# A change to a kernel

A Trainium2 kernel in Tile. Each change is traced through the code before it is run; then its result is given, and at the end why.

## The inputs

From the reference program:

~~~python
D_MODEL = 1024
BATCH = 1
SEQ = 1024
DEPTH = 1
CHUNK = 64
D_MIX = D_MODEL
SSD_WIDTH = D_MIX // 2
ATTN_WIDTH = D_MIX - SSD_WIDTH
SSD_HEAD_DIM = 64
SSD_HEADS = SSD_WIDTH // SSD_HEAD_DIM
SSD_GROUPS = 2
SSD_HPG = SSD_HEADS // SSD_GROUPS
SSD_STATE = 128
SSD_CONV = 4
SSD_CHUNK = CHUNK
XBC_DIM = SSD_WIDTH + 2 * SSD_GROUPS * SSD_STATE
ATTN_HEAD_DIM = 64
ATTN_HEADS = ATTN_WIDTH // ATTN_HEAD_DIM
LEFT_CHUNKS = 8
BAND = (LEFT_CHUNKS + 1) * CHUNK
MAX_REL = 128
N_REL = 2 * MAX_REL + 1
FFN_DIM = 2816
FFN_CONV = 3
ADA_DIM = 6 * D_MODEL
IN_SIZES = (SSD_WIDTH, XBC_DIM, SSD_HEADS, ATTN_WIDTH, ATTN_WIDTH, ATTN_WIDTH)
IN_DIM = sum(IN_SIZES)
IN_SPLITS = [int(v) for v in np.cumsum(IN_SIZES)[:-1]]
EPS = 1e-6
kernel_name = "hymba_ssd_chunkattn_convffn_adaln"
_drawn_inputs = setup_inputs
def setup_inputs(seed: int = 0) -> dict:
    key = jax.random.key(seed)
    ks = jax.random.split(key, 24)
    f32 = jnp.float32
    nrm = lambda k, shape, sc: jax.random.normal(k, shape, f32) * sc
    u = jax.random.uniform(ks[10], (DEPTH, SSD_HEADS), f32)
    dt0 = jnp.exp(u * (jnp.log(0.1) - jnp.log(0.001)) + jnp.log(0.001))
    return {
        "x": nrm(ks[0], (BATCH, SEQ, D_MODEL), 1.0),
        "c": nrm(ks[1], (BATCH, D_MODEL), 1.0),
        "norm_mix_w": 1.0 + nrm(ks[2], (DEPTH, D_MODEL), 0.05),
        "w_ada": nrm(ks[3], (DEPTH, D_MODEL, ADA_DIM), 0.02),
        "b_ada": nrm(ks[4], (DEPTH, ADA_DIM), 0.02),
        "w_in": nrm(ks[5], (DEPTH, D_MODEL, IN_DIM), D_MODEL ** -0.5),
        "ssd_conv_w": nrm(ks[6], (DEPTH, SSD_CONV, XBC_DIM), SSD_CONV ** -0.5),
        "ssd_conv_b": nrm(ks[7], (DEPTH, XBC_DIM), 0.02),
        "dt_bias": dt0 + jnp.log(-jnp.expm1(-dt0)),
        "a_log": jnp.log(jax.random.uniform(ks[8], (DEPTH, SSD_HEADS), f32, 1.0, 16.0)),
        "d_skip": 1.0 + nrm(ks[9], (DEPTH, SSD_HEADS), 0.1),
        "ssd_norm_w": 1.0 + nrm(ks[11], (DEPTH, SSD_WIDTH), 0.05),
        "rel_bias": nrm(ks[12], (DEPTH, ATTN_HEADS, N_REL), 0.5),
        "w_out": nrm(ks[13], (DEPTH, D_MIX, D_MODEL), D_MIX ** -0.5),
        "norm_ffn_w": 1.0 + nrm(ks[14], (DEPTH, D_MODEL), 0.05),
        "w_up": nrm(ks[15], (DEPTH, D_MODEL, 2 * FFN_DIM), D_MODEL ** -0.5),
        "ffn_conv_w": nrm(ks[16], (DEPTH, FFN_CONV, 2 * FFN_DIM), FFN_CONV ** -0.5),
        "w_down": nrm(ks[17], (DEPTH, FFN_DIM, D_MODEL), FFN_DIM ** -0.5),
        "final_norm_w": 1.0 + nrm(ks[18], (D_MODEL,), 0.05),
    }
def setup_inputs(seed=0):
    import zlib
    import numpy as np
    out = dict(_drawn_inputs(seed))
    spreads = {}
    factors = {'norm_mix_w': 3.016,
     'ssd_conv_b': 7.607,
     'd_skip': 27.256,
     'ssd_norm_w': 4.061,
     'rel_bias': 3.727,
     'norm_ffn_w': 2.862}
    for name, (base, spread) in spreads.items():
        noise = np.random.default_rng([zlib.crc32(name.encode()), seed]).standard_normal(out[name].shape)
        drawn = base * np.exp(spread * noise) if base else spread * noise
        out[name] = __import__('jax').numpy.asarray(drawn.astype(out[name].dtype))
    for name, factor in factors.items():
        out[name] = (out[name] * factor).astype(out[name].dtype)
    return out
~~~

## The kernel

This version passes the check below. Parts that the changes do not touch are left out, as marked.

~~~python
from contextlib import ExitStack
import numpy as np
import concourse.bass as bass
import concourse.tile as tile
from concourse import mybir
from concourse.masks import make_identity
from concourse._compat import with_exitstack
F32 = mybir.dt.float32
F32R = mybir.dt.float32r
AF = mybir.ActivationFunctionType
ALU = mybir.AluOpType
PSUM = bass.MemoryType.PSUM
P = 128
D = 1024
S = 1024
KT = D // P
NT = S // P
# ... lines 18 to 29 left out
B_ADA, NMIX, NFFN, SNW, SCW, SCB, FCW, DTB, ALOG, DSK = (
    0, 48, 56, 64, 68, 100, 108, 240, 248, 256)
NPK = 264
SH_M, SC_M, G_M, SH_F, SC_F, G_F = (8 * i for i in range(6))
def f32(ap):
    return ap.bitcast(F32)
class InOrder:
    def __init__(self, tc, eng):
        self.tc, self.eng, self.on, self.last = tc, eng, False, None
    def __getattr__(self, name):
        op = getattr(self.eng, name)
        if not self.on:
            return op
        def issue(*a, **k):
            with self.tc.issue_after(self.last) if self.last else ExitStack():
                i = op(*a, **k)
            self.last = i.ins
# ... lines 47 to 49 left out
def tile_block(ctx: ExitStack, tc: tile.TileContext, x, crep, pk, w_ada, w_first, w_ft, w_z,
               w_out, w_up, w_down, bias, fnw, out, dbg=None):
    nc = tc.nc
    V, A, T = (InOrder(tc, e) for e in (nc.vector, nc.scalar, nc.tensor))
# ... lines 54 to 57 left out
    def mm3(ps, lh, ll, rh, rl, start, stop, more=False):
        T.matmul(ps, lh, rh, start=start, stop=False, skip_group_check=more)
        T.matmul(ps, lh, rl, start=False, stop=False, skip_group_check=more)
        T.matmul(ps, ll, rh, start=False, stop=stop, skip_group_check=more)
    def split(hi, lo, src, ehi, elo, scale=None):
        if scale is not None:
            A.activation(hi, src, AF.Copy, scale=scale)
            V.scalar_tensor_tensor(lo, src, scale, f32(hi), op0=ALU.mult, op1=ALU.subtract)
            return
        i = A.activation(hi, src, AF.Copy) if ehi is A else ehi.tensor_copy(hi, src)
        return i, elo.tensor_tensor(lo, src, f32(hi), ALU.subtract)
    const = ctx.enter_context(tc.tile_pool(name="const", bufs=1))
    rw = ctx.enter_context(tc.tile_pool(name="rw", bufs=1, reuse_waits="tile"))
    es_l = ExitStack()
    wu = es_l.enter_context(tc.tile_pool(name="wu", bufs=2, reuse_waits="tile"))
    dram = ctx.enter_context(tc.tile_pool(name="dram", bufs=1, space=bass.MemoryType.DRAM))
    pkt = const.tile([P, 272], F32, name="pkt")[:, 0:NPK]
# ... lines 75 to 77 left out
    ident = const.tile([P, P], F32, name="ident")
# ... lines 79 to 95 left out
    nc.sync.dma_start(pkt, pk)
    make_identity(nc, ident)
# ... lines 98 to 102 left out
    def mod_col(ft, t, at=None):
        nc.sync.dma_start(t, w_ada[ft])
        with tc.issue_after(at) if at else ExitStack():
            V.tensor_tensor_reduce(out=t, in0=t, in1=rowa, scale=1.0, scalar=0.0,
                                   op0=ALU.mult, op1=ALU.add, accum_out=modc[:, ft:ft + 1])
    def row_of(cols, dst, psp, tag, bufs, ones, tmp):
        for hh in range(2):
            t = tmp()
            ps = psp.tile([P, 512], F32, tag=tag, bufs=bufs, name="rowps")
            V.tensor_tensor(t.rearrange("p (a b) -> p a b", a=4),
                            ident.unsqueeze(1).to_broadcast([P, 4, P]),
                            cols[:, 4 * hh:4 * hh + 4].unsqueeze(2).to_broadcast([P, 4, P]), ALU.mult)
            T.matmul(ps, ones, t, start=True, stop=True)
            A.activation(dst[hh], ps, AF.Copy)
    wls = []
    def wu_pair(src, hieng, loeng):
# ... lines 119 to 121 left out
        if not wls:
            wls.append(wu.tile([P, 2, 1024], F32R, tag="w2", bufs=1, name="wl"))
        wl = wls[0][:, rawc[0] % 2, :]
        split(wh, wl, t, hieng, loeng)
# ... lines 126 to 148 left out
    V.tensor_scalar(rowb, rowa, 0.5, None, op0=ALU.mult)
    A.activation(rowa, rowb, AF.Tanh)
    V.scalar_tensor_tensor(rowa, rowa, 1.0, rowb, op0=ALU.add, op1=ALU.mult)
# ... lines 152 to 155 left out
    def mod_scale(dst, sc, nw, kt, n=1):
        t = stat(n)
        V.tensor_tensor(t, modc[:, sc + kt:sc + kt + n], pkt[:, B_ADA + sc + kt:B_ADA + sc + kt + n],
                        ALU.add)
        V.scalar_tensor_tensor(dst[:, kt:kt + n], t, 1.0, pkt[:, nw + kt:nw + kt + n],
                               op0=ALU.add, op1=ALU.mult)
    def mod_shift(dst, sh, kt, n=1):
        V.tensor_tensor(dst[:, kt:kt + n], modc[:, sh + kt:sh + kt + n],
                        pkt[:, B_ADA + sh + kt:B_ADA + sh + kt + n], ALU.add)
    V.tensor_scalar(pkt[:, SCW:FCW], pkt[:, SCW:FCW], 0.5, None, op0=ALU.mult)
    V.tensor_scalar(pkt[:, SNW:SCW], pkt[:, SNW:SCW], 512.0 ** 0.5, None, op0=ALU.mult)
    qk = {}
    vv = vp.tile([P, NT, 2, 2, 2, 64], F32R, name="v")
# ... lines 169 to 171 left out
    def evac_qkv(p, which, hh, ps, tmp, tps):
        d = qk[p]
        c = slice(hh * 512, hh * 512 + 512)
        rows = ((slice(0, 64), slice(64, 128)), (slice(64, 128), slice(0, 64)))
        if which == 0:
            for q, (r, o) in zip(d["q"], rows):
                split(q[r, c], q[o, c], ps[r, :], A, V, scale=0.125)
        elif which == 1:
            for kh, kl, (r, o) in zip(d["kh"], d["kl"], rows):
                split(kh[r, c], kl[r, c], ps[r, :], A, V)
                for k in (kh, kl):
                    nc.sync.dma_start(f32(k[o, c]), f32(k[r, c]))
        else:
            A.activation(tmp, ps, AF.Copy)
            for j in range(4):
                T.transpose(tps[:, j * P:(j + 1) * P], tmp[:, j * P:(j + 1) * P], ident)
            b = slice(4 * hh, 4 * hh + 4)
            tv = tps.rearrange("p (a h b) -> p a h b", a=4, h=2)
            split(d["v"][:, b, :, 0, :], d["v"][:, b, :, 1, :], tv, A, V)
    def norm_to(xt, dst, ms):
        A.activation(dst, xt, AF.Square, scale=1.0 / 32.0, accum_out=ms)
    def h_block(tps, a, b, kt, hi, lo, tmp):
        A.activation(tmp, tps, AF.Identity, scale=a[:, kt:kt + 1], bias=b[:, kt:kt + 1])
# ... lines 195 to 203 left out
    for st in range(NT):
        xts.append(qk_tile(F32))
    for p in (0, 1):
        new_pair(p)
    for st in range(4):
# ... lines 209 to 214 left out
        V.tensor_scalar(xts[st], xts[st], r, None, op0=ALU.mult)
    for st in range(4):
        norm1(st)
    adw = wu.tile([P, 2, 1024], F32, tag="w2", bufs=1, name="adat2")
    def first_qk(acc, n, hh, kts):
        w = slice(n * P, (n + 1) * P)
        for kt in kts:
            mm3(c4(acc), wsh[:, kt, w], ws_lo(kt)[:, w], *ht(hh, kt), kt == 0, kt == KT - 1)
    def first_v(vps, hh, kts):
        for b, ps in enumerate(vps):
            for kt in kts:
                h = T.on
                T.on, T.last = True, T.last if h else None
# ... lines 228 to 230 left out
                T.on = h
    def evac_v(vps, hh):
        for b, ps in enumerate(vps):
            st = 4 * hh + 2 * b
            o = vv[:, st:st + 2].rearrange("p j q h s d -> p (j q h) s d")
            split(o[:, :, 0, :], o[:, :, 1, :], ps.rearrange("p j (a d) -> p (j a) d", d=64), A, V)
    for hh in range(2):
# ... lines 238 to 244 left out
        for kt in range(KT):
            if hh == 0:
# ... lines 247 to 252 left out
                split(wsh[:, kt, :], ws_lo(kt), t, A, V)
                for st in range(4, NT):
# ... lines 255 to 259 left out
            for j in range(4):
                T.transpose(tps[:, j * P:(j + 1) * P], xts[4 * hh + j][:, kt * P:(kt + 1) * P], ident)
# ... lines 262 to 268 left out
        T.on, T.last = True, None
        if hh == 0:
# ... lines 271 to 277 left out
            A.activation(k1, accs[3], AF.Copy)
# ... lines 279 to 283 left out
        T.on = False
# ... lines 285 to 289 left out
    ya = yp.tile([P, NT, 512], F32, tag="y", name="ya")
# ... lines 291 to 296 left out
    def tp_tile():
        return ps1.tile([P, 512], F32, tag="tp", bufs=2, name="tp")
    def attn_scores(p, i, bt):
# ... lines 300 to 304 left out
        st = [s_tile(), s_tile()]
        for h in range(2):
            for pi, (a, w) in enumerate(parts):
                for ti, kn in enumerate(("kh", "kl")):
                    T.matmul(st[h][:, 512 * pi:512 * pi + w], d["q"][h][:, i * P:(i + 1) * P],
                             d[kn][h][:, j0 * P + a:j0 * P + a + w], start=ti == 0, stop=ti == 1)
        res = []
        for h in range(2):
# ... lines 313 to 320 left out
            V.tensor_tensor_reduce(out=dst, in0=src, in1=bsl, scale=-1.0, scalar=3e38,
                                   op0=ALU.add, op1=ALU.min, accum_out=nm)
            pv_ = pt_[:, 0:n]
            A.activation(pv_, pv_, AF.Exp, scale=-1.0, bias=nm, accum_out=rs)
            rr = stat()
            last_v[:] = [V.reciprocal(rr, rs).ins]
            G.tensor_scalar(pv_, pv_, rr, None, op0=ALU.mult)
            res.append(pt_)
        return res
    def attn_pv(p, u, h, p0, p1):
# ... lines 331 to 334 left out
        for j in range(lo1, i0 + 1):
            blocks.append((j, 0, 256))
        blocks.append((i1, 128, 128))
        if lo0 < lo1:
            blocks.append((lo0, 0, 128))
# ... lines 340 to 342 left out
        while done < nb:
            bank, used = [], 0
            while done + len(bank) < nb and used + blocks[done + len(bank)][2] <= 512:
                b = blocks[done + len(bank)]
                bank.append((b, used))
                used += b[2]
            tps = tp_tile()
            for (j, c0, n), o in bank:
                if c0 == 0:
                    T.transpose(tps[:, o:o + P], p0[:, (j - lo0) * P:(j - lo0 + 1) * P], ident)
                if c0 + n == 256:
                    o1 = o + P - c0
                    T.transpose(tps[:, o1:o1 + P], p1[:, (j - lo1) * P:(j - lo1 + 1) * P], ident)
# ... lines 356 to 358 left out
            split(hi, lo, tps[:, 0:used], A, V)
            for bi, ((j, c0, n), o) in enumerate(bank):
                g = done + bi
                w = d["v"][:, j, h, :, :].rearrange("p a b -> p (a b)")
                T.matmul(pv[:, c0:c0 + n], w, hi[:, o:o + n], start=g == 0, stop=False)
                T.matmul(pv[:, c0:c0 + n], w, lo[:, o:o + n], start=False, stop=g == nb - 1)
            done += len(bank)
        r = slice(64 * h, 64 * h + 64)
        tl = ptp.tile([64, 256], F32, tag="tl", bufs=2, name="tl")
        A.activation(tl, pv[64:128, :], AF.Copy)
# ... lines 369 to 371 left out
    last_v, early = [], {}
    mtq, todo = [], [m + kt for m in (G_M, SC_F, SH_F, G_F) for kt in range(KT)]
    def attention(p, extra=()):
        extra = dict(extra)
        bt = []
        for h in range(2):
# ... lines 378 to 381 left out
            bt.append(t)
        for u in range(4):
# ... lines 384 to 387 left out
            if p == 3:
                if u < 2:
                    early[4 + 2 * u] = wu_pair(w_ft[4 + 2 * u], A, G)
# ... lines 391 to 394 left out
    def gemm_ft(wh, wl, outs):
        for hh in range(2):
            for kt in range(KT):
                w = slice(kt * P, (kt + 1) * P)
                mm3(c4(outs[hh]), wh[:, w], wl[:, w], *ht(hh, kt), kt == 0, kt == KT - 1)
    def gemm_part(p, which):
# ... lines 401 to 405 left out
        for hh in range(2):
            tmp = tps = None
            if which == 2:
                tmp, tps = p_tile()[:, 0:512], tp_tile()
            evac_qkv(p, which, hh, outs[hh], tmp, tps)
    def conv_silu(ft, dst, th2):
        wh, wl = early.pop(ft) if ft in early else wu_pair(w_ft[ft], A, G)
        ps = s_tile()
        gemm_ft(wh, wl, [ps[:, 0:512], ps[:, 512:1024]])
        w = [pkt[:, SCW + 4 * ft + j:SCW + 4 * ft + j + 1] for j in range(4)]
        A.activation(dst, ps, AF.Identity, scale=w[3], bias=pkt[:, SCB + ft:SCB + ft + 1])
# ... lines 417 to 419 left out
        for hh in range(2):
            c = slice(hh * 512, hh * 512 + 512)
            th = th2()
            A.activation(th, dst[:, c], AF.Tanh)
            last = V.scalar_tensor_tensor(dst[:, c], th, 1.0, dst[:, c], op0=ALU.add, op1=ALU.mult)
        return last.ins
# ... lines 426 to 430 left out
            gemm_part(p + 1, w)
    mtq += [qk_tile(F32) for _ in range(6)][2:]
    attention(3)
    es_at.close()
    xsp = es_y.enter_context(tc.tile_pool(name="xsp", bufs=1, side="right", reuse_waits="tile"))
    xs = xsp.tile([P, NT, 512], F32, name="xs")
    x1 = (ya, xs)
    es_b = ExitStack()
    bcx = es_b.enter_context(tc.tile_pool(name="bcx", bufs=1, side="right", reuse_waits="tile"))
    bt_ = [bcx.tile([P, S], F32, name=f"bt{g}") for g in range(2)]
    ct_ = [bcx.tile([P, S], F32, name=f"ct{g}") for g in range(2)]
    thp = es_b.enter_context(tc.tile_pool(name="thp", bufs=1, side="right", reuse_waits="tile"))
    def th512():
        return thp.tile([P, 512], F32, tag="th", bufs=2, name="th")
    bcp = es_b.enter_context(tc.tile_pool(name="bcp", bufs=1, side="right", reuse_waits="tile"))
    zs = bcp.tile([P, NT, 520], F32, name="zs")
    sm = {n: bcp.tile([P, 64], F32, name="sm_" + n)
          for n in ("e", "t", "t2", "p", "dt")}
    sm["nx"], sm["adt"] = sm["p"], sm["e"]
    adh = bcp.tile([P, 64], F32R, name="adh")
    adl = bcp.tile([P, 64], F32R, name="adl")
    ex3 = bcp.tile([P, 192], F32, name="ex3")
    for i, n in enumerate(("ea", "de", "cd")):
        sm[n] = ex3[:, 64 * i:64 * i + 64]
    tle1 = bcp.tile([P, 2, P], F32, name="tle1")
    tle, ones = tle1[:, 0, :], tle1[:, 1, :]
    sgtr = bcp.tile([P, P], F32R, name="sgtr")
    na = bcp.tile([P, 16], F32, name="na")[:, 0:8]
    wos = bcp.tile([P, 3, D], F32, name="wos")
    es_t = ExitStack()
    es_g = ExitStack()
    gm1 = es_g.enter_context(tc.tile_pool(name="gmp", bufs=1, side="left")).tile([P, 512], F32, name="gm1")
    wosc, stc_, pin = [0], [0], []
    def stage():
        i, stc_[0] = (0, 1, 2, 3, 4, 0, 1, 4)[stc_[0]], stc_[0] + 1
        return wos[:, i, :] if i < 3 else raws[:, i - 3, :]
    def conv_mods(n, at):
        for _ in range(CMODS[n]):
            wosc[0] += 1
            mod_col(todo.pop(0), wos[:, wosc[0] % 3, :], at)
    for g in range(2):
        conv_mods(2 * g, conv_silu(4 + g, bt_[g], th512))
        conv_mods(2 * g + 1, conv_silu(6 + g, ct_[g], th512))
    sgt_ = th512()[:, 0:P]
    G.memset(ones, 1.0)
    G.affine_select(out=tle, in_=ones, compare_op=ALU.is_ge, fill=0.0, base=0,
                    pattern=[[1, P]], channel_multiplier=-1)
    G.affine_select(out=sgt_, in_=ones, compare_op=ALU.is_gt, fill=0.0, base=0,
                    pattern=[[-1, P]], channel_multiplier=1)
    V.tensor_copy(sgtr, sgt_)
    sgt = f32(sgtr)
    for ft in range(4):
        xt = bcp.tile([P, S], F32, tag="rm", bufs=2, name="xst")
        conv_mods(4 + ft, conv_silu(ft, xt, th512))
        for hh in range(2):
            tps = tp_tile()
            for j in range(4):
                T.transpose(tps[:, j * P:(j + 1) * P], xt[:, (4 * hh + j) * P:(4 * hh + j + 1) * P],
                            ident)
            A.activation(xs[:, 4 * hh:4 * hh + 4, ft * P:(ft + 1) * P],
                         tps.rearrange("p (a b) -> p a b", a=4), AF.Copy)
    halves = [slice(0, 512), slice(512, 1024)]
    order = [4, 5, 6, 7, 0, 1, 2, 3]
    ws = [[], []]
    def wout_load(dh, j):
        t = stage()
        for b in range(2):
            nc.sync.dma_start(t[:, b * 512:(b + 1) * 512], w_out[order[2 * j + b], :, halves[dh]])
        return t
    def wout_fold(t):
        tv = t.rearrange("p (a b) -> p a b", a=2)
        V.tensor_tensor(tv, tv, rowb[:, 0:512].unsqueeze(1).to_broadcast([P, 2, 512]), ALU.mult)
# ... lines 503 to 516 stand in the diff
    wzp = es_t.enter_context(tc.tile_pool(name="wzp", bufs=1, side="right", reuse_waits="tile"))
    def wz_weights(ch):
        ws = []
        for a in range(4):
            th_ = wzp.tile([P, 2, 288], F32R, tag="wzh", bufs=WZB, name="wzh")[:, :, 0:260]
            tl_ = wzp.tile([P, 2, 288], F32R, tag="wzl", bufs=WZB, name="wzl")[:, :, 0:260]
            t = raw_tile(520)
            nc.sync.dma_start(t, w_z[ch, :, a * 520:(a + 1) * 520])
# ... lines 525 to 531 stand in the diff
            ps = s_tile()[:, 0:260]
        for kt in range(KT):
# ... lines 534 to 539 stand in the diff
        V.scalar_tensor_tensor(zs[:, st, ch * 260:ch * 260 + nz], th[:, 0:nz], 1.0, ps[:, 0:nz],
                               op0=ALU.add, op1=ALU.mult)
# ... lines 542 to 547 stand in the diff
        V.scalar_tensor_tensor(c8(sm["nx"]), dtr, -1.0, dtr, op0=ALU.mult, op1=ALU.min)
        A.activation(sm["e"], sm["nx"], AF.Exp)
        A.activation(na, pkt[:, ALOG:ALOG + 8], AF.Exp)
        V.tensor_scalar(sm["t"], sm["e"], 2.0, None, op0=ALU.add)
        V.reciprocal(sm["t"], sm["t"])
        V.tensor_tensor(sm["t"], sm["t"], sm["e"], ALU.mult)
        V.tensor_tensor(sm["t2"], sm["t"], sm["t"], ALU.mult)
        V.tensor_scalar(sm["p"], sm["t2"], 1.0 / 15.0, None, op0=ALU.mult)
        for k in range(6, 0, -1):
            V.scalar_tensor_tensor(sm["p"], sm["p"], 1.0 / (2 * k + 1), sm["t2"], op0=ALU.add,
                                   op1=ALU.mult)
        V.scalar_tensor_tensor(sm["p"], sm["p"], 1.0, sm["t"], op0=ALU.add, op1=ALU.mult)
        V.tensor_scalar(c8(sm["t"]), dtr, 0.0, None, op0=ALU.max)
        V.scalar_tensor_tensor(sm["dt"], sm["p"], 2.0, sm["t"], op0=ALU.mult, op1=ALU.add)
# ... lines 562 to 568 stand in the diff
        A.activation(ex3, dps[:, 0:192], AF.Exp)
    def hb(n, c):
        return sm[n][:, c * 8:c * 8 + 8].unsqueeze(2).to_broadcast([P, 8, 64])
    def h8(ap):
        return ap.rearrange("p (h d) -> p h d", h=8)
    chain = []
    def pe(op, *a, **k):
        with tc.issue_after(chain[0]) if chain and chain[0] else ExitStack():
# ... lines 577 to 622 stand in the diff
    gbias = [pkt[:, B_ADA + o:B_ADA + o + 8] for o in (G_M, G_F)]
    V.tensor_tensor(gcol[:, 0:8], modc[:, G_M:G_M + 8], gbias[0], ALU.add)
    WORDER = [(0, 0), (0, 1), (1, 0), (1, 1), (0, 2), (0, 3), (1, 2), (1, 3)]
    wt = {}
    def wout_get(*slots):
        for j in slots:
            wt[j] = wout_load(*WORDER[j])
    for st in range(NT):
        z_tile(1, st, wz)
        if st == 0:
            row_of(gcol[:, 0:8], (rowb[:, 0:512], gm1), ps1, "tp", 2, ones, rm512)
            wout_get(0, 1, 4)
        if st == 2:
            V.tensor_tensor(gcol[:, 8:16], modc[:, G_F:G_F + 8], gbias[1], ALU.add)
            row_of(gcol[:, 8:16], [rowa[:, h] for h in halves], ps1, "tp", 2, ones, rm512)
        if st in (3, 4, 5):
            j = (0, 1, 4)[st - 3]
# ... lines 640 to 658 stand in the diff
    ps2b = es_p2b.enter_context(tc.tile_pool(name="ps2b", bufs=1, space=PSUM, side="left",
                                             reuse_waits="tile"))
    es_p2a = ExitStack()
    ps2a = es_p2a.enter_context(tc.tile_pool(name="ps2a", bufs=1, space=PSUM, side="right",
                                             reuse_waits="tile"))
    sp = es_b.enter_context(tc.tile_pool(name="sp", bufs=1, side="right", reuse_waits="tile"))
    state = [sp.tile([P, 512], F32, name=f"state{i}") for i in range(2)]
    def x_tile():
        return ps2b.tile([P, 512], F32, tag="x", bufs=PB[1], name="xps")
    def sg_tile():
        return ps2a.tile([P, 512], F32, tag="seg", bufs=PB[2], name="sg")
    def ssd_tile(name):
        return ps2a.tile([P, 512], F32, tag="ssd", bufs=PB[3], name=name)
    def ssd_y(c, xdt, xdd, cb, ms_):
        cs = slice(c * P, (c + 1) * P)
        prev, cur = state[c % 2], state[(c + 1) % 2]
        ydp = ssd_tile("ydp")
        for h in range(8):
            pe(T.matmul, ydp[:, h * 64:h * 64 + 64], ms_[h // 4][:, h % 4, :],
               xdt[:, h * 64:h * 64 + 64], start=True, stop=True)
        y = sp.tile([P, 512], F32, tag="yy", bufs=2, name="yy")
        G.tensor_tensor(h8(y), h8(xs[:, c, :]),
                        pkt[:, DSK:DSK + 8].unsqueeze(2).to_broadcast([P, 8, 64]), ALU.mult)
        t = sp.tile([P, 512], F32, tag="yt", bufs=2, name="yt")
        if c > 0:
            yop = ssd_tile("yop")
            for g in range(2):
                pe(T.matmul, yop[:, g * 256:g * 256 + 256], ct_[g][:, cs], prev[:, g * 256:g * 256 + 256],
                   start=True, stop=True)
        if c < NT - 1:
            stp = ssd_tile("stp")
            for g in range(2):
                pe(T.matmul, stp[:, g * 256:g * 256 + 256], cb[:, 2 + g, :],
                   xdd[:, g * 256:g * 256 + 256], start=True, stop=True)
            if c > 0:
                G.tensor_tensor(h8(cur), h8(prev), hb("cd", c), ALU.mult)
                V.tensor_tensor(cur, stp, cur, ALU.add)
            else:
                A.activation(cur, stp, AF.Copy)
        V.tensor_tensor(y, ydp, y, ALU.add)
        if c > 0:
            V.tensor_tensor(h8(t), h8(yop), hb("ea", c), ALU.mult)
            V.tensor_tensor(y, y, t, ALU.add)
        V.tensor_tensor(y, y, zs[:, c, 0:512], ALU.mult)
        ms = stat()
        A.activation(t, y, AF.Square, accum_out=ms)
        r = rstd(ms, 512.0 * EPS)
        A.activation(y, y, AF.Copy, scale=r)
        return y
    def ssd_turn(c, y):
        tps = x_tile()
        for j in range(4):
            pe(T.transpose, tps[:, j * P:(j + 1) * P], y[:, j * P:(j + 1) * P], ident)
        A.activation(xs[:, c, :], tps, AF.Copy)
    x1d = dram.tile([S, D], F32, name="x1d")
    gfd = dram.tile([P, D], F32, name="gfd")
    nc.sync.dma_start(gfd, rowa)
    NM = (KH + 1) // 2
    def kn(m):
        return min(2, KH - 2 * m)
    gd = {}
    for m in range(NM):
        for n, names in (("x", ("b11",)), ("y", ("t1", "t3")), ("z", ("t2", "t4", "b21", "b22"))):
            t = gd[n, m] = dram.tile([kn(m), P, len(names), 512], F32, name=f"g{n}{m}")
            for j, g in enumerate(names):
                gd[g, m] = t[:, :, j, :]
    mod_scale(affn, SC_F, NFFN, 0, KT)
    mod_shift(bffn, SH_F, 0, KT)
    xr_, yq, wps, xrs = {}, {}, {}, []
    def wout_rhs(st, part):
        if st < NT:
            y = yq[st, part] = wu.tile([P, 2, 4, P], F32R, tag="wh", name="yhl")
            split(y[:, 0], y[:, 1], x1[part][:, st, :].rearrange("p (a b) -> p a b", a=4), A, V)
    def wout_half(n, ks=slice(0, 8), fill=()):
        st, part = n // 2, n % 2
        if ks.start == 0:
            if part == 0:
                if not xrs:
                    xrs.append(wu.tile([P, 2, 2, 512], F32, tag="w2", bufs=1, name="xr"))
                xr_[st] = xrs[0][:, st % 2]
                nc.sync.dma_start(xr_[st].rearrange("p a b -> p (a b)"), x[st * P:(st + 1) * P, :])
                wps[st] = [ps2b.tile([P, 512], F32, tag="wo", bufs=PB[0], name="wops")
                           for _ in range(2)]
            for q in ((0,), (1, 2))[n] if n < 2 else (n + 1,):
                wout_rhs(q // 2, q % 2)
        y = yq[st, part]
        for dh, k in [(dh, k) for dh in range(2) for k in range(4)][ks]:
            w = ws[dh][4 * part + k]
            ps = wps[st][dh]
            f, l = part == 0 and k == 0, part == 1 and k == 3
            pe(T.matmul, ps, y[:, 0, k, :], w[0], start=f, stop=False)
            pe(T.matmul, ps, y[:, 0, k, :], w[1], start=False, stop=False)
            pe(T.matmul, ps, y[:, 1, k, :], w[0], start=False, stop=l)
        if part == 1 and ks.stop == 8:
            wout_row(st, *fill)
    def wout_row(st, mid=(), end=()):
        xr = xr_.pop(st)
        m = [stat(), stat()]
        for dh in range(2):
            src = wps[st][dh]
            if dh:
                src = x1[dh][:, st, :]
                V.tensor_tensor(src, wps[st][dh], gm1, ALU.mult)
            V.tensor_tensor(xr[:, dh, :], src, xr[:, dh, :], ALU.add)
            nc.scalar.dma_start(x1d[st * P:(st + 1) * P, halves[dh]], xr[:, dh, :])
            A.activation(x1[dh][:, st, :], xr[:, dh, :], AF.Square, scale=1.0 / 32.0, accum_out=m[dh])
        for fn in mid:
            fn()
        scale_[:] = [(st, xr, rstd2(m))]
        for fn in end:
            fn()
        if not chain:
            row_scale()
    scale_ = []
    def row_scale(at=None):
        for st, xr, r in scale_:
            for dh in range(2):
                with tc.issue_after(at) if at else ExitStack():
                    if st == NT - 1 and dh == 1:
                        V.tensor_scalar(x1[dh][:, st, :], xr[:, dh, :], r, None, op0=ALU.mult)
                    else:
                        A.activation(x1[dh][:, st, :], xr[:, dh, :], AF.Copy, scale=r)
        scale_[:] = []
    def rstd2(m):
        ms, r = stat(), stat()
        V.scalar_tensor_tensor(ms, m[0], EPS, m[1], op0=ALU.add, op1=ALU.add)
# ... lines 785 to 798 stand in the diff
            wout_half(c)
    ssd_turn(*turn)
    chain[:] = []
    row_scale()
    es_b.close()
    es_p2a.close()
    es_h = ExitStack()
    hc1 = es_h.enter_context(tc.tile_pool(name="hc1", bufs=1, side="right", reuse_waits="tile"))
    hp = es_h.enter_context(tc.tile_pool(name="hp", bufs=1, side="right", reuse_waits="tile"))
    hca = es_h.enter_context(tc.tile_pool(name="hca", bufs=1, side="right", reuse_waits="tile"))
    hq = es_h.enter_context(tc.tile_pool(name="hq", bufs=1, side="right", reuse_waits="tile"))
    es_f = ExitStack()
    ps3 = es_f.enter_context(tc.tile_pool(name="ps3", bufs=1, space=PSUM, side="right",
                                          reuse_waits="tile"))
    hb_, hr = {}, {}
    def h_new(pool, n):
        hb_[n] = [pool.tile([P, 4, 512], F32R, tag=n + p, name=n + p) for p in "hl"]
    def h_raw(sts):
        g, half = len(sts), sts[0] // 4
        for k0 in range(0, KT, 4 // g):
            tps = x_tile()
            for a in range(4 // g):
                kt = k0 + a
                for i, st in enumerate(sts):
                    o = (a * g + i) * P
                    T.transpose(tps[:, o:o + P], x1[kt // 4][:, st, kt % 4 * P:(kt % 4 + 1) * P], ident)
            for a in range(4 // g):
                kt = k0 + a
                n = (("b11", "b12"), ("b21", "b22"))[kt // 4][half]
                o = hr[n][:, kt % 4, sts[0] % 4 * P:(sts[0] % 4 + g) * P]
                i_, sc, bs = tps[:, a * g * P:(a + 1) * g * P], affn[:, kt:kt + 1], bffn[:, kt:kt + 1]
                if kt >= 4 and sts == (NT - 1,):
                    V.tensor_scalar(o, i_, sc, bs, op0=ALU.mult, op1=ALU.add)
                else:
                    A.activation(o, i_, AF.Identity, scale=sc, bias=bs)
    def h_split(n, src, j=slice(0, 4), c=slice(0, 512)):
        split(hb_[n][0][:, j, c], hb_[n][1][:, j, c], hr[src][:, j, c], A, V)
    def a_tile():
        return hp.tile([P, 2, S], F32, tag="a", bufs=2, name="a")
    rc = [0]
    HOMES = ((rw, "w0"), (rw, "w1"), (wu, "w2"), (hq, "r12"), (hq, "r22"))
    FIRST, AGAIN = (0, 1, 2, 0, 1, 3, 4), (2, 0, 1, 3, 4)
    def ring():
        n, rc[0] = rc[0], rc[0] + 1
        i = FIRST[n] if n < 7 else AGAIN[(n - 7) % 5]
        pool, tag = HOMES[i]
        return pool.tile([P, 2, 2, 512], F32R, tag=tag, bufs=1, name="w")
    cgc, cgt = [0], []
    def c_tile(n):
        if n == "v":
            return wu.tile([P, S], F32, tag="wh", name="cv")
        if not cgt:
            cgt.append(hca.tile([P, 2, S], F32, tag="cg", name="cg"))
        cgc[0] += 1
        return cgt[0][:, cgc[0] % 2, :]
    def wsplit(src, n=2):
        w = ring()[:, :, 0:n, :]
        last_split[:] = split(w[:, 0], w[:, 1], src, A, V)
        return w
    last_split = []
    PRODS = dict(P1=(0, "b11", "X"), P2=(1, "b21", "X"), Q4=(2, "t4", "Y"), Q5=(4, "t1", "Z"),
                 Q6=(5, "t2", "Y"), Q7=(6, "t3", "Y"), P3=(7, "b22", "Z"))
    class Unit:
        def __init__(self, i):
            self.i, self.b, self.ps, self.w, self.done = i, (ya, xs)[i // KH], {}, {}, set()
            nc.sync.dma_start(self.b[:, 0, :], w_up[i, :, 0, :])
            nc.sync.dma_start(self.b[:, 1:4, :], w_up[i, :, 1:4, :])
        def sums(self, rows=(4, 5, 6, 7)):
            b = self.b
            for o, i0, i1 in ((4, 2, 3), (5, 4, 0), (6, 0, 3), (7, 5, 1)):
                if o not in rows:
                    continue
                V.tensor_tensor(b[:, o, :], b[:, i0, :], b[:, i1, :], ALU.add)
# ... lines 872 to 875 left out
        def product(self, p):
# ... lines 877 to 881 left out
            for kt in range(4):
                c = slice(kt * P, (kt + 1) * P)
# ... lines 884 to 886 left out
        def post(self, p, ps):
            if p == "P1":
                self.v = c_tile("v")
                A.activation(self.v[:, 0:512], ps, AF.Copy)
# ... lines 891 to 894 left out
            elif p == "P2":
                if "Q6" not in self.done:
                    self.g = c_tile("g")
                A.activation(self.g[:, 0:512], ps, AF.Copy)
# ... lines 899 to 909 left out
        def conv(self, s, c):
            a = self.a[:, s, :]
            w = [pkt[:, FCW + 6 * self.i + 3 * s + j:FCW + 6 * self.i + 3 * s + j + 1] for j in range(3)]
            A.activation(a, c, AF.Copy, scale=w[2])
# ... lines 914 to 947 left out
    for sts in ((0, 1), (2, 3)):
        h_raw(sts)
        c = slice(sts[0] * P, sts[-1] * P + P)
        for n in ("b11", "b21"):
            h_split(n, n, c=c)
        for n in (0, 1):
            wout_half(8 + sts[0] + n)
# ... lines 955 to 958 left out
    sums(slice(0, 256))
    for n in (12, 13):
        wout_half(n)
    T.on = True
    wout_half(14)
# ... lines 964 to 967 left out
    V.on = A.on = True
    h_raw((6,))
    sums(slice(256, 384))
    u0, u1 = units
    row = lambda u, o: (lambda: u.sums((o,)))
    wout_half(15, fill=([row(u0, 4), row(u1, 4)], [row(u0, 5)]))
# ... lines 974 to 978 left out
    c = slice(384, 512)
# ... lines 980 to 991 left out
    def h_last(n, src):
        for j in range(2):
            h_split(n, src, slice(2 * j, 2 * j + 2))
# ... lines 995 to 1013 left out
    def prep_s4(units):
        w = ring()
        for j, u in enumerate(units):
            split(w[:, 0, j, :], w[:, 1, j, :], u.b[:, 7, :], A, V)
# ... lines 1018 to 1020 left out
    V.on = A.on = T.on = False
# ... lines 1022 to 1028 left out
    bufs = {}
# ... lines 1030 to 1043 left out
    def load(key, m):
# ... lines 1045 to 1059 left out
        with tc.issue_after(last_load[0]) if last_load else ExitStack():
            i = nc.sync.dma_start(t, src.rearrange("k p c -> p k c"))
        last_load[:] = [i.ins]
# ... lines 1063 to 1077 left out
    def down_first():
        loads(("a11", "b11"), range(NM - 1))
        loads(("a11",), (NM - 1,))
        pre = []
        for m in range(2):
            a, b = res["a11", m], take("b11", m)
            pre.append((wsplit(a), wsplit(b)))
            los.append(last_split[1].ins)
        return pre
    for q in range(KH):
# ... lines 1088 to 1091 left out
        order = ("Q7", "Q4", "P3") if q == 0 else ("P1", "Q6", "Q5", "Q7", "P2", "Q4", "P3")
        for n, p in enumerate(order):
            for u in units:
                if p not in u.w and p != "P3":
                    u.prep(p, order[n + 1])
            if p == "P3" and q:
                prep_s4(units)
            if p == "P3" and q == KH - 1:
                pre = down_first()
            with tc.issue_after(los[0]) if los else ExitStack():
# ... lines 1102 to 1121 left out
    def add(o, a, b):
        with tc.issue_after(los[max(0, len(los) - 3)]):
# ... lines 1124 to 1140 left out
    def split_pair(p, m):
        ab = [wsplit(t, kn(m)) for t in operands(p, m)]
        los.append(last_split[1].ins)
        pump()
        return ab
    def step(ps, ab, k, sts):
        a, b = (t[:, :, k % 2, :] for t in ab)
        for st in sts:
            c = slice(st * P, (st + 1) * P)
            mm3(ps[st], b[:, 0, c], b[:, 1, c], a[:, 0, :], a[:, 1, :], k == 0, k == KH - 1)
    def product(p, ps, ready=(), tail=False, between=None):
        last = []
        for m in RM:
            ab = ready[m] if m < len(ready) else split_pair(p, m)
            if between:
                between(m)
            for k in range(2 * m, 2 * m + kn(m)):
                if tail and m >= NM - 2:
                    last.append((ab, k))
                else:
                    step(ps, ab, k, R4)
        return last
# ... lines 1163 to 1165 left out
    def gate(t, st, dh):
        V.tensor_tensor(t, t, gf[:, halves[dh]], ALU.mult)
        x = xt_()
        with tc.issue_after(last_load[0]):
            nc.sync.dma_start(x, x1d[st * P:(st + 1) * P, halves[dh]])
        V.tensor_tensor(t, t, x, ALU.add)
    def final(st, lo, hi):
        t = fins[st % 3]
        m = [stat(), stat()]
        for dh, src in enumerate((lo, hi)):
            A.activation(t[:, halves[dh]], src, AF.Square, scale=1.0 / 32.0, accum_out=m[dh])
# ... lines 1177 to 1183 left out
    with tc.issue_after(last_split[0].ins), tc.issue_after(last_split[1].ins):
# ... lines 1185 to 1190 left out
    def late(m):
        if m == 3:
            with tc.issue_after(last_split[0].ins), tc.issue_after(last_split[1].ins):
# ... lines 1194 to 1201 left out
    product("P1", X, pre, between=late)
    p1, u2 = (rows([c_tile(n), c_tile(n)]) for n in "gv")
    for st in R4:
        A.activation(p1[st], X[st], AF.Copy)
    X = banks("e")
    product("Q5", X)
    for st in R4:
        A.activation(q5[st], X[st], AF.Copy)
    X = banks("d")
    product("Q6", X)
    for st in R4:
        V.tensor_tensor(u2[st], p1[st], X[st], sub)
    for st in R4:
# ... lines 1215 to 1218 left out
    for st in R4:
        V.tensor_tensor(u3[st], X[st], u2[st], sub)
    for st in R4:
        V.tensor_tensor(u2[st], u2[st], q5[st], ALU.add)
        V.tensor_tensor(q5[st], u3[st], q5[st], sub)
    for st in R4:
# ... lines 1225 to 1228 left out
    for st in R4:
        V.tensor_tensor(u3[st], u3[st], X[st], ALU.add)
    for st in R4:
# ... lines 1232 to 1234 left out
    W = banks("d")
    last = product("P2", W, tail=True)
    for st in R4:
        V.tensor_tensor(u2[st], u2[st], Z[st], ALU.add)
    for st in R4:
        gate(u2[st], 4 + st, 0)
        final(4 + st, u2[st], q5[st])
    for st in R4:
        for ab, k in last:
# ... lines 1244 to 1253 left out
def _layout(i):
    a = {k: np.asarray(v) for k, v in i.items()}
    w_in = a["w_in"][0]
    cols = lambda v, n: v.reshape(n, P).T
# ... lines 1258 to 1270 left out
    wz = np.concatenate([w_in[:, 0:512], w_in[:, 1536:1544]], axis=1)
    w_z = wz.reshape(KT, P, 2, 260).transpose(2, 1, 0, 3).reshape(2, P, KT * 260)
# ... lines 1273 to 1276 left out
    arrs = dict(
        x=a["x"][0], crep=np.broadcast_to(a["c"], (P, D)), pk=pk,
        w_ada=a["w_ada"][0].T.reshape(48, P, D), w_first=w_first, w_ft=w_ft, w_z=w_z,
# ... lines 1280 to 1282 left out
def kernel(**inputs):
# ... lines 1284 to 1288 left out
    for name, v in _layout(inputs).items():
        arrays[f"in_{name}_dram"] = v
        args.append(nc.dram_tensor(f"in_{name}_dram", v.shape, mybir.dt.from_np(v.dtype),
# ... lines 1292 to 1297 left out
~~~

## The check

Each version is built for the chip and then run in the instruction-level simulator with its race detector on. The run must end, and the outputs must be finite and agree with the reference within bounds. A version can fail by a data race, a semaphore race, a deadlock, NaN or inf, wrong values, a read of memory that it has not written, or a refusal by the build. The simulator fills memory that was never written with NaN and refuses most reads of bytes that still belong to an earlier tile. Tile gives a tile its slot at its first write; tiles of one tag take their slots in the order in which the code first writes them, while other ready work may be reordered; a deadlock over slots is found when the kernel is built.

## Change 1, to the kernel above

~~~diff
--- before.py
+++ after.py
@@ -503,14 +503,13 @@
     def wout_split(slot, t):
         dh, j = WORDER[slot]
         h, l = (n[slot // 4][:, slot % 4].rearrange("p a b -> p (a b)") for n in (hth, htl))
-        with tc.issue_after(pin[0]), tc.issue_after(pin[1]):
-            if j < 2:
-                split(h, l, t, A, V)
-            else:
-                for b in range(2):
-                    c = slice(512 * b, 512 * b + 512)
-                    k = SNW + order[2 * j + b]
-                    split(h[:, c], l[:, c], t[:, c], A, V, scale=pkt[:, k:k + 1])
+        if j < 2:
+            split(h, l, t, A, V)
+        else:
+            for b in range(2):
+                c = slice(512 * b, 512 * b + 512)
+                k = SNW + order[2 * j + b]
+                split(h[:, c], l[:, c], t[:, c], A, V, scale=pkt[:, k:k + 1])
         ws[dh] += [(h[:, k:k + 512], l[:, k:k + 512]) for k in (0, 512)]
     def rm512():
         return bcp.tile([P, S], F32, tag="rm", bufs=2, name="gt")[:, 0:512]
@@ -525,7 +524,7 @@
             split(th_, tl_, t.rearrange("p (a b) -> p a b", a=2), A, V, scale=0.5)
             ws.append((th_, tl_))
         return ws
-    def z_tile(ch, st, wz):
+    def z_mm(ch, st, wz):
         if st % 4 > 1:
             ps = psv.tile([P, 512], F32, tag=("acc", "pv")[st % 4 - 2], bufs=1, name="zps")[:, 0:260]
         else:
@@ -534,6 +533,8 @@
             mm3(ps, hth[st // 4][:, st % 4, kt, :], htl[st // 4][:, st % 4, kt, :],
                 wz[kt // 2][0][:, kt % 2, :],
                 wz[kt // 2][1][:, kt % 2, :], kt == 0, kt == KT - 1)
+        return ps
+    def z_evac(ch, st, ps):
         nz = 260
         th = wzp.tile([P, 272], F32, tag="zt", bufs=1, name="zt")
         A.activation(th[:, 0:nz], ps[:, 0:nz], AF.Tanh)
@@ -542,6 +543,8 @@
         if ch == 1:
             V.scalar_tensor_tensor(zs[:, st, 512:520], ps[:, 252:260], 2.0,
                                    pkt[:, DTB:DTB + 8], op0=ALU.mult, op1=ALU.add)
+    def z_tile(ch, st, wz):
+        z_evac(ch, st, z_mm(ch, st, wz))
     def dt_prep():
         dtr = zs[:, :, 512:520]
         c8 = lambda t: t.rearrange("p (c h) -> p c h", c=8)
@@ -562,7 +565,8 @@
         V.scalar_tensor_tensor(sm["adt"].rearrange("p (c h) -> p c h", c=8),
                                sm["dt"].rearrange("p (c h) -> p c h", c=8), -1.0,
                                na.unsqueeze(1).to_broadcast([P, 8, 8]), op0=ALU.mult, op1=ALU.mult)
-        pin[:] = [i.ins for i in split(adh, adl, sm["adt"], A, V)]
+        split(adh, adl, sm["adt"], A, V)
+    def dt_sums():
         dps = tp_tile()
         for i, m in enumerate((tle, sgt, ones)):
             T.matmul(dps[:, 64 * i:64 * i + 64], m, sm["adt"], start=True, stop=True)
@@ -577,46 +581,57 @@
             i = op(*a, **k)
         if chain:
             chain[0] = i.ins
-    def ssd_pre(c, xp_, sgp_, between=None):
-        cs = slice(c * P, (c + 1) * P)
+    def pre_x(c):
         xdt = bcp.tile([P, 512], F32, tag="xdt", bufs=2, name="xdt")
         xdd = bcp.tile([P, 512], F32, tag="xdd", bufs=2, name="xdd")
         V.tensor_tensor(h8(xdt), h8(xs[:, c, :]), hb("dt", c), ALU.mult)
         G.tensor_tensor(h8(xdd), h8(xdt), hb("de", c), ALU.mult)
+        return xdt, xdd
+    def pre_rm(c, g):
+        rm = bcp.tile([P, 2, 4, P], F32R, tag="rm", bufs=2, name="rm")
+        hs = slice(c * 8 + 4 * g, c * 8 + 4 * g + 4)
+        for h in range(4):
+            A.activation(rm[:, 0, h, :], tle, AF.Copy, scale=f32(adh)[:, hs.start + h:hs.start + h + 1])
+        if g == 0:
+            V.tensor_tensor(rm[:, 1], tle.unsqueeze(1).to_broadcast([P, 4, P]),
+                            f32(adl)[:, hs].unsqueeze(2).to_broadcast([P, 4, P]), ALU.mult)
+        else:
+            for h in range(4):
+                A.activation(rm[:, 1, h, :], tle, AF.Copy,
+                             scale=f32(adl)[:, hs.start + h:hs.start + h + 1])
+        return rm
+    def pre_sg(rm, sg):
+        for i in range(2):
+            pe(T.matmul, sg, sgtr, rm[:, i].rearrange("p h l -> p (h l)"), start=i == 0, stop=i == 1)
+        return sg
+    def pre_cb(c, cbp):
+        cs = slice(c * P, (c + 1) * P)
+        for i in range(2):
+            pe(T.matmul, cbp[:, i * P:(i + 1) * P], bt_[i][:, cs], ct_[i][:, cs],
+               start=True, stop=True)
+        for i in range(2):
+            pe(T.transpose, cbp[:, (2 + i) * P:(3 + i) * P], bt_[i][:, cs], ident)
+        cb = bcp.tile([P, 4, P], F32, tag="cb", bufs=1, name="cb")
+        V.tensor_tensor(cb.rearrange("p (a b) l -> p a b l", a=2),
+                        cbp.rearrange("p (a b l) -> p a b l", a=2, b=2),
+                        tle1.unsqueeze(2).to_broadcast([P, 2, 2, P]), ALU.mult)
+        return cb
+    def pre_m(g, sg, cb):
+        m = th512().rearrange("p (h l) -> p h l", h=4)
+        pin1 = A.activation(m, sg.rearrange("p (h l) -> p h l", h=4), AF.Exp)
+        pin2 = V.tensor_tensor(m, m, cb[:, g:g + 1, :].to_broadcast([P, 4, P]), ALU.mult)
+        pin[:] = [pin1.ins, pin2.ins]
+        return m
+    def ssd_pre(c, xp_, sgp_, between=None, early=None):
+        xdt, xdd = early["x"] if early else pre_x(c)
         ms_ = []
         for g in range(2):
-            rm = bcp.tile([P, 2, 4, P], F32R, tag="rm", bufs=2, name="rm")
-            hs = slice(c * 8 + 4 * g, c * 8 + 4 * g + 4)
-            for h in range(4):
-                A.activation(rm[:, 0, h, :], tle, AF.Copy, scale=f32(adh)[:, hs.start + h:hs.start + h + 1])
+            sg = pre_sg(early[g] if early else pre_rm(c, g), sgp_())
             if g == 0:
-                V.tensor_tensor(rm[:, 1], tle.unsqueeze(1).to_broadcast([P, 4, P]),
-                                f32(adl)[:, hs].unsqueeze(2).to_broadcast([P, 4, P]), ALU.mult)
-            else:
-                for h in range(4):
-                    A.activation(rm[:, 1, h, :], tle, AF.Copy,
-                                 scale=f32(adl)[:, hs.start + h:hs.start + h + 1])
-            sg = sgp_()
-            for i in range(2):
-                pe(T.matmul, sg, sgtr, rm[:, i].rearrange("p h l -> p (h l)"), start=i == 0, stop=i == 1)
-            if g == 0:
-                cbp = xp_()
-                for i in range(2):
-                    pe(T.matmul, cbp[:, i * P:(i + 1) * P], bt_[i][:, cs], ct_[i][:, cs],
-                       start=True, stop=True)
-                for i in range(2):
-                    pe(T.transpose, cbp[:, (2 + i) * P:(3 + i) * P], bt_[i][:, cs], ident)
-                cb = bcp.tile([P, 4, P], F32, tag="cb", bufs=1, name="cb")
-                V.tensor_tensor(cb.rearrange("p (a b) l -> p a b l", a=2),
-                                cbp.rearrange("p (a b l) -> p a b l", a=2, b=2),
-                                tle1.unsqueeze(2).to_broadcast([P, 2, 2, P]), ALU.mult)
+                cb = pre_cb(c, xp_())
                 if between:
                     between()
-            m = th512().rearrange("p (h l) -> p h l", h=4)
-            pin1 = A.activation(m, sg.rearrange("p (h l) -> p h l", h=4), AF.Exp)
-            pin2 = V.tensor_tensor(m, m, cb[:, g:g + 1, :].to_broadcast([P, 4, P]), ALU.mult)
-            ms_.append(m)
-        pin[:] = [pin1.ins, pin2.ins]
+            ms_.append(pre_m(g, sg, cb))
         return xdt, xdd, cb, ms_
     wz = wz_weights(1)
     gcol = const.tile([P, 16], F32, name="gcol")
@@ -640,19 +655,45 @@
             wout_fold(wt[j])
     wz = wz_weights(0)
     wout_get(5, 2)
-    for st in range(NT):
-        z_tile(0, st, wz)
-        if st == 0:
-            wout_fold(wt[5])
-            dt_prep()
-        if st == 3:
-            for j in (0, 1, 2):
-                wout_split(j, wt[j])
-            wout_get(3, 6, 7)
-            pre0 = ssd_pre(0, tp_tile, tp_tile)
-            wout_split(3, wt[3])
-        if st >= 4:
-            wout_split(st, wt[st])
+    V.on = A.on = T.on = True
+    V.last = A.last = T.last = None
+    zp = z_mm(0, 0, wz)
+    dt_prep()
+    z_evac(0, 0, zp)
+    wout_fold(wt[5])
+    zp = z_mm(0, 1, wz)
+    x0 = pre_x(0)
+    r0 = pre_rm(0, 0)
+    dt_sums()
+    z_evac(0, 1, zp)
+    wout_split(0, wt[0])
+    zp = z_mm(0, 2, wz)
+    r1 = pre_rm(0, 1)
+    g0 = pre_sg(r0, tp_tile())
+    z_evac(0, 2, zp)
+    zp = z_mm(0, 3, wz)
+    cb = pre_cb(0, tp_tile())
+    m0 = pre_m(0, g0, cb)
+    wout_split(1, wt[1])
+    z_evac(0, 3, zp)
+    zp = z_mm(0, 4, wz)
+    g1 = pre_sg(r1, tp_tile())
+    wout_split(2, wt[2])
+    wout_get(3, 6, 7)
+    m1 = pre_m(1, g1, cb)
+    pre0 = *x0, cb, [m0, m1]
+    z_evac(0, 4, zp)
+    zp = z_mm(0, 5, wz)
+    pre1 = {g: pre_rm(1, g) for g in range(2)}
+    pre1["x"] = pre_x(1)
+    z_evac(0, 5, zp)
+    zp = z_mm(0, 6, wz)
+    wout_split(3, wt[3])
+    wout_split(4, wt[4])
+    z_evac(0, 6, zp)
+    zp = z_mm(0, 7, wz)
+    wout_split(5, wt[5])
+    z_evac(0, 7, zp)
     es_t.close()
     es_p1.close()
     es_p2b = ExitStack()
@@ -785,14 +826,20 @@
         G.tensor_tensor(r, ms, mhalf[:, 0:1], ALU.pow)
         return r
     pre, turn = pre0, None
-    chain[:] = [None]
+    T.on = False
+    chain[:] = [T.last]
     for c in range(NT):
         y = ssd_y(c, *pre)
+        if c == 0:
+            wout_split(6, wt[6])
+            wout_split(7, wt[7])
+            V.on = A.on = False
         if turn:
             ssd_turn(*turn)
         turn = (c, y)
         if c < NT - 1:
-            pre = ssd_pre(c + 1, x_tile, sg_tile, lambda: wout_half(c, slice(0, 3)))
+            pre = ssd_pre(c + 1, x_tile, sg_tile, lambda: wout_half(c, slice(0, 3)),
+                          pre1 if c == 0 else None)
             row_scale(pin[0])
             wout_half(c, slice(3, 8))
         else:
~~~

### Trace

**Step 1. The hunks in order.**
- `wout_split` loses `issue_after(pin[0])` and `issue_after(pin[1])`. It touches `hth`/`htl` slots, stage tiles and `ws`.
- `z_tile` is cut into `z_mm` (PSUM `acc`, `pv`, `s_tile`) and `z_evac` (`zt`, `zs`).
- `dt_prep` now ends at `split(adh, adl, sm["adt"], A, V)`. The `dps` matmuls and `A.activation(ex3, dps[:, 0:192], AF.Exp)` move to `dt_sums`.
- `ssd_pre` is cut into `pre_x` (`xdt`, `xdd`), `pre_rm` (`rm`), `pre_sg`, `pre_cb` (`cb`) and `pre_m` (`th`, `pin`).
- The channel-0 z loop becomes a hand-written sequence with `V.on = A.on = T.on = True`.
- The SSD loop starts with `chain[:] = [T.last]`, moves splits 6 and 7 after `ssd_y(0)`, and passes `pre1` into the first `ssd_pre`.

**Step 2. `wout_split` over `hth`.** Does a split overwrite activations that a later z matmul still reads? `z_mm(0, st)` reads `hth[st // 4][:, st % 4, kt, :]`, and split `slot` writes `hth[slot // 4][:, slot % 4]`, so slot k must follow `z_mm(0, k)`. Slot 0 follows z_mm 0 and 1; slot 1 follows z_mm 3; slot 2 follows z_mm 4; slots 3 and 4 follow z_mm 6; slot 5 follows z_mm 7; slots 6 and 7 come in the SSD loop. Each write is traced after its reads, so Tile orders it as a write after read. The append order to `ws` is still 0 to 7, and 6 and 7 are appended before the first `wout_half`, which is called from `ssd_pre(1, ...)`.

**Step 3. Stage slots.** `stage()` yields 0, 1, 2, 3, 4, 0, 1, 4. The loads go: wt[0], wt[1], wt[4] in 0, 1, 2; wt[5], wt[2] in 3, 4; then wt[3], wt[6], wt[7] in 0, 1, 4. The last three reuse the places of wt[0], wt[1] and wt[2]. `wout_get(3, 6, 7)` stands after `wout_split(0)`, `(1)` and `(2)`, so no source is replaced before its read. `wout_fold(wt[5])` precedes `wout_split(5)`. The pool holding `raws` is left out, so whether slot 4 outlives `es_p1.close()` cannot be judged here.

**Step 4. `dt_prep` and its inputs.** It reads `zs[:, :, 512:520]`, written under `if ch == 1` for all eight `st` in the earlier loop. Running it before `z_evac(0, 0, zp)` is harmless: that evacuation with `ch == 0` writes columns 0 to 259 only. `sm["dt"]`, `sm["adt"]`, `adh` and `adl` are complete when it returns.

What is not complete is `ex3`. The code has `for i, n in enumerate(("ea", "de", "cd")): sm[n] = ex3[:, 64 * i:64 * i + 64]`. So `sm["de"]` is `ex3[:, 64:128]`, and its printed writer is the Exp that now stands in `dt_sums`.

**Step 5. `pre_x(0)` against `dt_sums()`.** The sequence reads:
`zp = z_mm(0, 1, wz)`, `x0 = pre_x(0)`, `r0 = pre_rm(0, 0)`, `dt_sums()`.

Does `pre_x(0)` need anything of `dt_sums`? Its first line, `V.tensor_tensor(h8(xdt), h8(xs[:, c, :]), hb("dt", c), ALU.mult)`, reads `sm["dt"]`, which has its own tile and is written in `dt_prep`. Its second line, `G.tensor_tensor(h8(xdd), h8(xdt), hb("de", c), ALU.mult)`, reads `sm["de"][:, 0:8]`, that is `ex3[:, 64:72]`.

At that point in program order nothing has written `ex3`. It is created by `ex3 = bcp.tile([P, 192], F32, name="ex3")`, and no printed line before `dt_sums` writes it. In the old code `dt_prep()` held the Exp and ran at `st == 0`, while `ssd_pre(0, ...)` ran at `st == 3`, so the read came after the write.

**Step 6. Can scheduling repair the order?** Tile derives dependencies from traced accesses. The GpSimd read comes first and the ScalarE write second, so the edge it can build is write after read: the Exp waits for the multiply. Reordering ready work cannot put the Exp first. `G` is not one of the engines placed in `InOrder`, but that changes nothing, since no edge asks the multiply to follow the Exp. The multiply therefore meets bytes that `ex3` never received, on every schedule. The same tile has no slot yet either, since a slot comes with the first write; the read is of memory without content of its own.

**Step 7. Consequence of that read.** Had it gone on, `xdd` for chunk 0 would be NaN or foreign data and reach `stp` in `ssd_y(0)`, then `state[1]`. The check stops earlier, at the read itself. The other early call, `pre1["x"] = pre_x(1)`, follows `dt_sums()` and is sound, as are `hb("ea", c)` and `hb("cd", c)` in `ssd_y`.

**Step 8. Tag `tp`, two slots.** The new order of first writes is `dps`, g0, `cbp`, g1. `cbp` waits for the Exp of `dps`, traced earlier on A. g1 waits for `pre_m(0, g0, cb)` or for the multiply of `pre_cb`, whichever frees its slot first, both also traced earlier. No in-order chain on A, V or T points backwards here, so no cycle is seen.

**Step 9. Tags `rm`, `th`, `cb`, `xdt`.** `rm` has two slots: r0 and r1 are read by `pre_sg` for g0 and g1 before `pre1` writes its two. Those are read in `ssd_pre(1)` before `pre_rm(2, 0)`. `th` holds m0 and m1 until the `ydp` matmuls of `ssd_y(0)`, and the next pair is written after. `cb` has one slot; its last chunk-0 reader is `stp`, traced before `pre_cb(1)`. `xdt` and `xdd` hold chunks 0 and 1, with chunk 2 after `ssd_y(0)`. Nothing stalls.

**Step 10. `pin` and `chain`.** `row_scale(pin[0])` at c = 0 finds `pin` set by `pre_m` of chunk 1. `T.last` is the last z matmul when `chain[:] = [T.last]` runs, so the `pe` chain starts behind it. Operands are legal: GpSimd touches SBUF only, and the PSUM sources go to A and V, in line with the Trainium skill's PSUM page, which bars GpSimd from PSUM.

**Step 11. Weighing.** The one certain fault is the GpSimd multiply in `pre_x(0)` reading `ex3[:, 64:72]` ahead of its only printed write in `dt_sums()`. The unseen pool of `raws` is merely possible and comes later. A read of unwritten memory is the direct name for this event. The forecast is a failure by that read.

Verdict before the run: it reads memory that it has not written, or goes out of bounds (chance of passing: 3 in 100).

### Result

The version read memory that it had not written, or went out of bounds.

~~~text
RuntimeError: Attempt to read data for sbuf tensor ex3_2870 (id: 227) accessed memory that's potentially conflicting with
  - p_2604 (line 296, id: 202)
~~~

## Trying a fix

Step 5 found this fault. The message's `ex3` is the tile whose bytes `pre_x(0)` reads before `dt_sums()` writes them; `p_2604` is an earlier tile that still holds those bytes. The repair is to put `dt_sums()` ahead of `pre_x(0)`; `pre_x(1)` already follows it.

~~~diff
--- before.py
+++ after.py
@@ -663,7 +663,7 @@
     wout_fold(wt[5])
     zp = z_mm(0, 1, wz)
-    x0 = pre_x(0)
     r0 = pre_rm(0, 0)
     dt_sums()
+    x0 = pre_x(0)
     z_evac(0, 1, zp)
     wout_split(0, wt[0])
~~~

The Exp now writes `ex3` before the GpSimd multiply reads `sm["de"]`, so Tile can order the read after the write. The move changes no slot count and no order among the tiles of tag `rm` or `tp`, and `pre_rm(0, 0)` needs nothing from `pre_x(0)`. The remaining risk is a second fault hidden by the first: stage slot 4 lies in `raws`, whose pool is left out, and splits 6 and 7 now run after the pools close. A pass is likelier. Chance of passing: 77 in 100.

The patched version passed the check.

The run confirms that this order is enough for the simulator; the patched version was not run on a chip. It cures the fault: the GpSimd multiply now follows the Exp that it needs. It gives up only the place of the `xdt` multiply ahead of `pre_rm(0, 0)` in the order on `V`. Moving `dt_sums()` directly above `x0 = pre_x(0)` would also put the Exp ahead of the multiply; that order was not run.

## Why change 1 failed

The rule that decides is in the check's text: most reads of bytes that still belong to an earlier tile are refused, the GpSimd read of `ex3` here among them. Before the change, one call held both the sums and the Exp, ahead of any reader. The message does not name the reading instruction; the code and the passing repair point to it. A chip would be harmed too (not run): by the code, leftover bytes would scale `xdd` and reach the state.

The trace in hindsight. Step 5 decided it by following the alias `sm["de"]` to its writer, and step 6 rightly held that no reordering helps.

Step 8 holds in its conclusion: the readers named in "`cbp` waits for the Exp of `dps`, traced earlier on A. g1 waits for `pre_m(0, g0, cb)`", and the multiply of `pre_cb`, which can free a slot for g1 too, are all traced before g1. With two slots of `tp`, the third and fourth first writes wait until a reader of an earlier `tp` tile has freed a slot; those readers are traced earlier among the printed lines, so no cycle arises.

Step 3 left the pool of `raws` open, as left out; the patched version passes with those lines untouched, which settles it for the simulator. The message adds the earlier tile, which the trace could not name.

To carry over. When a helper is split and one piece that writes a tile is moved later, look up every alias of that tile (here `sm["de"]` onto `ex3`) and check that each read still stands after the writing piece in program order.
